# A change to a kernel

A Trainium2 kernel in raw Bass. Each change is traced through the code before it is run; then its result is given, and at the end why.

## The inputs

From the reference program:

~~~python
D_MODEL = 1024
BATCH = 1
SEQ = 512
DEPTH = 1
D_FF = 2816
D_PLE = 256
D_GMLP = D_MODEL
N_SGU_GROUPS = 4
CHUNK = 128
D_POOL = D_MODEL
POOL_WINDOWS = (2, 4, 8, 16)
N_POOL_GROUPS = len(POOL_WINDOWS)
D_IN = 2 * D_GMLP + D_POOL + 2 * D_MODEL
EPS = 1e-6
PLE_DIM = 256
D_MIX = D_MODEL
HEAD_DIM = 64
RMS_EPS = 1e-6
CONV_W = D_MIX // 4
CONV_K = 3
NSA_HEADS = 6
NSA_KV_HEADS = 2
NSA_GROUP = NSA_HEADS // NSA_KV_HEADS
NSA_W = NSA_HEADS * HEAD_DIM
NSA_KV_W = NSA_KV_HEADS * HEAD_DIM
CMP_BLOCK = 32
CMP_STRIDE = 16
SLC_BLOCK = 64
SLC_TOPK = 16
WIN = 512
Q_BLOCK = 128
FORCE_SCORE = 1e4
DIL_PAIRS = ((128, 1), (512, 4), (2048, 16))
DIL_HEADS_PER_PAIR = 2
DIL_HEADS = DIL_HEADS_PER_PAIR * len(DIL_PAIRS)
DIL_W = DIL_HEADS * HEAD_DIM
DIL_BLOCK = 128
IN_SIZES = ((CONV_W,) * 4
            + (NSA_W,) + (NSA_KV_W,) * 6
            + (NSA_HEADS * 3, NSA_W)
            + (DIL_W,) * 4)
D_IN_2 = sum(IN_SIZES)
_drawn_inputs = setup_inputs
def setup_inputs(seed=0):
    out = dict(first_inputs(seed))
    for name, value in second_inputs(seed + 1).items():
        if name != "x":
            out[name + "_2"] = value
    return out
def setup_inputs(seed=0):
    import zlib
    import numpy as np
    out = dict(_drawn_inputs(seed))
    spreads = {}
    factors = {'ffn1_pre_g': 4.346,
     'ffn1_post_g': 6.114,
     'mix_pre_g': 3.965,
     'sgu_norm_g': 23.774,
     'sgu_b': 8.0,
     'pool_scale': 6.094,
     'mix_post_g': 4.649,
     'ffn2_pre_g': 7.28,
     'ffn2_post_g': 8.0,
     'ple_pre_g': 8.0,
     'ple_post_g': 5.193,
     'norm_mix_2': 3.697,
     'conv_b_2': 34.098,
     'cmp_pe_2': 3.257,
     'p_2': 4.297,
     'w_ple_gate_2': 6.116,
     'w_ple_proj_2': 4.275}
    for name, (base, spread) in spreads.items():
        noise = np.random.default_rng([zlib.crc32(name.encode()), seed]).standard_normal(out[name].shape)
        drawn = base * np.exp(spread * noise) if base else spread * noise
        out[name] = __import__('jax').numpy.asarray(drawn.astype(out[name].dtype))
    for name, factor in factors.items():
        out[name] = (out[name] * factor).astype(out[name].dtype)
    return out
~~~

## The kernel

This version passes the check below. Parts that the changes do not touch are left out, as marked.

~~~python
from contextlib import ExitStack
import concourse.bass as bass
from concourse import mybir
F32 = mybir.dt.float32
F32R = mybir.dt.float32r
BF16 = mybir.dt.bfloat16
ALU = mybir.AluOpType
ACT = mybir.ActivationFunctionType
AX = mybir.AxisListType.X
T = 512
D = 1024
KD = D // 128
NEG = -1.0e30
HUGE = 3.0e38
# ... lines 15 to 23 left out
    def event(self, key, by=1):
        self.n += by
        self.at[key] = self.n
        return self.sem, by
class Idle:
    def then_inc(self, sem, by):
        return self
class Engine:
    def __init__(self, e):
        self.e, self.met = e, {}
    def wait_ge(self, signal, key):
        if self.e and self.met.get(signal, 0) < signal.at[key]:
            self.met[signal] = signal.at[key]
            self.e.wait_ge(signal.sem, signal.at[key])
    def matmul(self, out, lhs, rhs, start, stop):
        return self.e.matmul(out, lhs, rhs, start=start, stop=stop) if self.e else Idle()
    def transpose(self, *a):
        return self.e.transpose(*a) if self.e else Idle()
    def activation(self, *a, **kw):
        return self.e.activation(*a, **kw) if self.e else Idle()
    def tensor_copy(self, *a):
        return self.e.tensor_copy(*a) if self.e else Idle()
# ... lines 46 to 49 left out
    def tensor_scalar(self, *a):
        return self.e.tensor_scalar(*a) if self.e else Idle()
    def tensor_reduce(self, *a, **kw):
        return self.e.tensor_reduce(*a, **kw) if self.e else Idle()
    def tensor_tensor_reduce(self, *a, **kw):
        return self.e.tensor_tensor_reduce(*a, **kw) if self.e else Idle()
    def reciprocal(self, *a):
        return self.e.reciprocal(*a) if self.e else Idle()
# ... lines 58 to 77 left out
def two_blocks(nc, A, out):
    ctx = ExitStack()
    with ctx:
        base, top = 16512, 229344
        place = {"at": base}
# ... lines 83 to 112 left out
        ident, _ = sb("ident", [128, 128], F32)
# ... lines 114 to 123 left out
        gates, _ = sb("gates", [128, 4, 18], F32)
# ... lines 125 to 145 left out
        qn = at("qn", [128, 3, T], F32, bh_o)
        kvn = at("kvn", [128, 4, T], F32, bh_o + 6144)
# ... lines 148 to 164 left out
        ptr = at("ptr", [128, 2, T], F32, f_o)
        prb = at("prb", [128, 4, T], F32, f_o + 4096)
        stat = at("stat", [128, 256], F32, f_o + 14336)
# ... lines 168 to 173 left out
        G = [ctx.enter_context(nc.psum_tensor(f"G{i}", [128, T], F32)) for i in range(4)]
        X = [ctx.enter_context(nc.psum_tensor(f"X{i}", [128, T], F32)) for i in range(4)]
# ... lines 176 to 194 left out
        score_done, p_turned, o_done = signal("score_done"), signal("p_turned"), signal("o_done")
        cmp_done = signal("cmp_done")
        w_hi, x_hi, squared, rooted = signal("w_hi"), signal("x_hi"), signal("squared"), signal("rooted")
        diag_act, activated, taken, exp_done = signal("diag_act"), signal("activated"), signal("taken"), signal("exp_done")
        pt_act, od_done, normed_act = signal("pt_act"), signal("od_done"), signal("normed_act")
        w_lo, x_lo, h_done, f_scaled = signal("w_lo"), signal("x_lo"), signal("h_done"), signal("f_scaled")
        r_done, diag_dve, rpre_done, mixed = signal("r_done"), signal("diag_dve"), signal("rpre_done"), signal("mixed")
        pt_dve, normed_dve = signal("pt_dve"), signal("normed_dve")
        scaled, h_summed = signal("scaled"), signal("h_summed")
        stored, nm_done, p_scaled = signal("stored"), signal("nm_done"), signal("p_scaled")
# ... lines 205 to 208 left out
        def add_units(group, pieces_of, nk, wid, ends):
            first = len(units)
# ... lines 211 to 232 left out
        def halves(name, w, nk, c0=0, cs=(0, 1)):
# ... lines 234 to 265 left out
        for r_ in range(3):
# ... lines 267 to 269 left out
        for r_ in range(3):
# ... lines 271 to 314 left out
        def tiles_of(hi, lo, key, n=KD, first=0):
            return [(hi[:, first + k, :], lo[:, first + k, :], (key, k)) for k in range(n)]
# ... lines 317 to 323 left out
        def along(group, tiles, ahead, background=None, pumps=(), hooks=None, leave=0):
            first, nk, _ = plan[group]
            for u in range(0, nk - 2 * leave, 2):
                ahead(first + u // 2)
                for ti in range(tiles):
                    if ti in pumps:
                        pump(background)
                    if hooks and (u, ti) in hooks:
                        hooks[u, ti]()
# ... lines 333 to 343 stand in the diff
            o = 28 * (n // 3) + 14 * j + n % 3 if n < DIL else 112 + 4 * (n - DIL) + j
            return stat[:, o:o + 1]
        def den_of(n, j):
            o = 28 * (n // 3) + 14 * j + 3 + n % 3 if n < DIL else 114 + 4 * (n - DIL) + j
            return stat[:, o:o + 1]
        def prob(n, j):
# ... lines 350 to 362 stand in the diff
        POST_OF = {x: st for st, x in BOUNDARY.items()}
        def ft(i, c):
            return ftok[:, i, c * 512:(c + 1) * 512]
        def part(k, half):
            return hs[k][:, half * 256:(half + 1) * 256]
# ... lines 368 to 370 left out
        def kept(i, c):
            return (stored if i % 2 else taken, ("h", i, c))
        def tensor(pe):
# ... lines 374 to 377 left out
            def gemm(group, x, tiles, by_token=False, order=None, pumps=(), hooks=None, ks=None, head=False, tail=False, banks=G, by_k=False):
                first, nk, wid = plan[group]
                order = order or list(range(tiles))
                chunks = [[u] for u in range(0, nk, 2)]
                if head:
                    chunks[0:2] = [[0, 2]]
                if tail:
                    chunks[-2:] = [[nk - 4, nk - 2]]
                if by_k:
                    del chunks[0:2]
                    for u in range(4):
                        n, kk = first + u // 2, u % 2
                        hi, lo, key = x[u]
                        for wi, xv in ((0, hi), (1, hi), (0, lo)):
                            pe.wait_ge(w_lo if wi else w_hi, n if kk else (n, "half"))
                            ready(x_lo if xv is lo else x_hi, key, None)
                            for m in order:
                                w = parts_of(n)[wi][:, kk * wid + m * 128:kk * wid + (m + 1) * 128]
                                t = pe.matmul(G[m][:, 0:T], w, xv, u == 0 and wi == 0 and xv is hi, False)
# ... lines 397 to 400 left out
                for chunk in chunks:
                    halves_ = (0, 1) if len(chunk) == 2 and not by_token else (None,)
                    parts = [(m, half) for half in halves_ for m in order]
                    for pi, (m, half) in enumerate(parts):
                        for u in chunk:
# ... lines 406 to 408 left out
                            for kk in range(kn):
# ... lines 410 to 416 left out
                                for wi, xv in ((0, hi), (1, hi), (0, lo)):
# ... lines 418 to 423 left out
                                    else:
                                        c0, c1 = (0, T) if half is None else (256 * half, 256 * half + 256)
# ... lines 426 to 451 left out
            def turn(k):
# ... lines 453 to 486 left out
            def prepare():
# ... lines 488 to 491 left out
                pe.wait_ge(const, "ident")
                pe.transpose(X[2][:, 0:96], rows[:, :], ident[0:96, 0:96]).then_inc(*prep_mm.event("cols"))
# ... lines 494 to 523 left out
            pe.wait_ge(const, "ident")
            fill(2)
            pe.wait_ge(g_in, "g")
            pe.transpose(X[2][:, 0:8], rows[0:8, :], ident[0:8, 0:8]).then_inc(*prep_mm.event("g"))
# ... lines 528 to 602 left out
            def embed(p, load):
                for k in range(2):
# ... lines 605 to 607 left out
                    for i in range(4):
                        t = pe.transpose(X[3][:, i * 128:(i + 1) * 128], prow[:, i, k * 128:(k + 1) * 128], ident[:, :])
# ... lines 610 to 617 left out
            for i in range(4):
                for c in range(2):
                    n = plan["pp", c][0]
                    bank = G[(2 * i + c) % 4]
# ... lines 622 to 638 left out
            gemm(("dv",), XT["x4"], 4, by_token=True, head=True, hooks=head_hooks("p4", True, {}))
            g_free[0:3] = [[(h_done, ("x4", 2 * b + 1, 1))] for b in range(1, 4)]
            gemm(("dq",), XT["x4"], 3, banks=X[1:], hooks=pre_hooks("s4"))
            g_free[:] = [[(taken, ("dv", i))] for i in range(4)]
            gemm(("dk",), XT["x4"], 3)
# ... lines 644 to 660 stand in the diff
            def turn_p(n):
# ... lines 662 to 669 stand in the diff
                        pe.wait_ge(*copied(n - 1, j))
                    pe.wait_ge(p_scaled, (n, j))
                    for b in range(blocks(n)):
                        t = pe.transpose(t_bank(n, j)[:, b * 128:(b + 1) * 128], prob(n, j)[:, b * 128:(b + 1) * 128], ident[:, :])
                    t.then_inc(*p_turned.event((n, j)))
            def dilated():
                def scores(n):
                    i, gi = pairs_dil[n]
                    pe.wait_ge(stored, ("dq", gi))
                    pe.wait_ge(stored, ("dk", gi))
                    score(n, i, 0 if gi else 128 * max(i - 1, 0), dq[:, gi, :], dk[:, gi, :])
                def weigh(n):
                    i, gi = pairs_dil[n]
                    bank = G[3] if i % 2 else X[3]
                    if gi == 0:
                        if i == 0:
                            pe.wait_ge(scaled, ("p", 1))
                        elif i == 1:
                            pe.wait_ge(scaled, ("vg", 3))
                        else:
                            pe.wait_ge(od_done, i - 2)
                    nb = blocks(n)
                    pe.wait_ge(*copied(n, 0))
                    pe.wait_ge(*copied(n, 1))
                    for b in range(nb):
                        kt = i + 1 - nb + b
                        for j in range(2):
                            t = pe.matmul(bank[64 * j:64 * j + 64, gi * 128:gi * 128 + 128],
                                          dv[:, kt, 128 * gi + 64 * j:128 * gi + 64 * j + 64],
                                          ptr[:, j, b * 128:(b + 1) * 128], b == 0, b == nb - 1)
                    t.then_inc(*o_done.event(n))
                for n in range(4):
                    scores(n)
# ... lines 703 to 715 left out
            def turn_pe():
                pe.wait_ge(pe_in, "pe")
                pe.wait_ge(pt_dve, (DIL - 1, 1))
                pe.wait_ge(pt_act, (DIL - 1, 0))
# ... lines 720 to 723 left out
            def compress():
                pe.wait_ge(nm_done, (DIL - 1, 1))
# ... lines 726 to 728 left out
                def hidden(kv, l0, l1):
                    pe.wait_ge(mixed, ("blk", kv))
                    if kv:
                        pe.wait_ge(od_done, 2)
                    for l in range(l0, l1):
                        for g in range(2):
                            sl = slice(64 * g, 64 * g + 64)
                            to = 64 * (g ^ kv)
                            t = pe.matmul(X[3 * kv][to:to + 64, 0:31], w1s[sl, kv, l, :], (blk1 if kv else blk)[sl, :, l], l == 0, l == 31)
                    if l1 == 32:
                        t.then_inc(*cmp_done.event(("h", kv)))
                def coarse_scores(i0, i1):
                    for i in range(i0, i1):
                        for r_ in range(3):
                            pe.wait_ge(stored, ("q", r_))
                            for g in range(2):
                                v = X[g][:, 0:384].rearrange("p (a n) -> p a n", n=32)
                                sl = slice(64 * g, 64 * g + 64)
                                t = pe.matmul(v[:, i * 3 + r_, 0:31], qn[sl, r_, i * 128:(i + 1) * 128], kcs[sl, 0:31], True, True)
# ... lines 748 to 756 left out
                for g in range(2):
                    sl = slice(64 * g, 64 * g + 64)
# ... lines 759 to 765 left out
                for g in range(2):
                    sl = slice(64 - 64 * g, 128 - 64 * g)
                    if g:
                        pe.wait_ge(cmp_done, ("v", 0))
                    t = pe.matmul(X[2][0:31, 128 + 64 * g:192 + 64 * g], hcs[sl, 1, 0:31], w2s[sl, 1, :], True, True)
                    t.then_inc(*cmp_done.event(("v", g)))
                coarse_scores(2, 4)
# ... lines 773 to 783 stand in the diff
                        if r_:
                            pe.wait_ge(*((pt_dve, (DIL + 8 * r_ - 1, 1)) if g else (pt_act, (DIL + 8 * r_ - 1, 0))))
                        for i in range(4):
# ... lines 787 to 793 stand in the diff
                    if b == 0:
                        if i == 0:
                            pe.wait_ge(*((od_done, 3) if r_ == 1 else (od_done, 2) if r_ == 0 else (mixed, ("ob", 0))))
                        pe.wait_ge(mixed, "vcs")
# ... lines 798 to 827 stand in the diff
                yield from sparse()
            background.append(attention())
            gemm(("vg",), XT["x4"], 4, by_token=True, pumps=(1,))
            for t_no, (name, m, n) in enumerate(tiles_in):
                b = t_no % 2
                if t_no >= 2:
                    pe.wait_ge(stored, tiles_in[t_no - 2][0:2])
# ... lines 835 to 837 left out
                for k in range(KD):
                    hi, lo, _ = XT["x4"][k]
                    for wi, xv in ((0, hi), (1, hi), (0, lo)):
                        t = pe.matmul(G[b][:, :], (whi, wlo)[wi][:, n % SLOTS, k * 128:(k + 1) * 128], xv,
# ... lines 842 to 848 left out
            g_free[:] = [[(stored, tiles_in[-1 if m == len(tiles_in) % 2 - 1 or (m == 1 and len(tiles_in) % 2 == 0) else -2][0:2])]
                         for m in range(2)] + [[(pt_dve, (PAIRS - 1, 1))], [(mixed, ("ob", 1))]]
# ... lines 851 to 855 left out
            def to_token(i, c):
                if c:
                    pe.wait_ge(*kept(i, 0))
                elif i < 2:
                    pe.wait_ge(exp_done, (PAIRS - 1, 1))
                elif i == 2:
                    pe.wait_ge(pt_act, (PAIRS - 1, 0))
# ... lines 863 to 872 left out
            def gates(blocks_):
                first = plan["pg2", 1][0]
# ... lines 875 to 907 left out
        def scalar(act):
            background = []
            split = {"n": 0, "reach": 0}
            def split_hi():
# ... lines 912 to 919 left out
                act.activation(parts_of(n)[0][:, 0:size], raw[:, n % SLOTS, 0:size], ACT.Copy).then_inc(*w_hi.event(n))
# ... lines 921 to 923 left out
            def operand(x, k, src):
                hi, _, key = x[k]
                act.activation(hi, src, ACT.Copy).then_inc(*x_hi.event(key))
            def root_f(st, i, bias=None):
# ... lines 928 to 930 left out
                act.activation(rpost[:, i:i + 1], ss1[:, i:i + 1], ACT.Sqrt, bias=bias0[:, i:i + 1] if bias is None else bias,
                               scale=1.0 / D).then_inc(*rooted.event((st, i)))
# ... lines 933 to 938 left out
            def norm_f(st, i):
                act.wait_ge(r_done, (st, i))
                of = ftok[:, i, :] if st == "p4" else ft(i, 0)
                act.activation(of, of, ACT.Copy, scale=rpost[:, i:i + 1]).then_inc(*normed_act.event((st, i)))
            def cross(st, pre, gain, head, factor):
                x = XT[BOUNDARY[st]]
                key = BOUNDARY[st]
                first = plan[head][0]
                def take(k, half):
                    act.wait_ge(h_done, (key, k, half))
                    act.activation(x[k][0][:, half * 256:half * 256 + 256], part(k, half), ACT.Copy,
                                   scale=col(gain, k)).then_inc(*x_hi.event((key, k, half)))
# ... lines 951 to 993 left out
            def start_hi(k):
                act.wait_ge(h_done, ("x0", k))
                act.wait_ge(scaled, "g")
                act.activation(xh[:, k, :], hs[k], ACT.Copy, scale=col("ffn1_pre_g", k)).then_inc(*x_hi.event(("x0", k)))
            def root(st, key):
                act.wait_ge(sum_done, (st, key))
                act.activation(rtok[:, :], X[0][:, 0:4], ACT.Sqrt, bias=eps[:, 0:1], scale=1.0 / D).then_inc(*rooted.event(st))
# ... lines 1001 to 1072 left out
            for c in range(2):
                if c:
                    along(("v", c), 4, ahead)
                for i in range(4):
                    act.wait_ge(acc_done, (("v", c), i))
                    act.wait_ge(r_done, "s1")
                    act.activation(vtok[:, i, c * 512:(c + 1) * 512], G[i][:, :], ACT.Gelu_apprx_tanh,
                                   scale=rtok[:, i:i + 1]).then_inc(*activated.event(("v", i, c)))
# ... lines 1081 to 1096 left out
            def windows(c):
                def hi(j):
                    act.wait_ge(mixed, ("diff", j))
                    act.activation(bh[:, j, :], diff[:, j, :], ACT.Copy).then_inc(*x_hi.event(("diff", j)))
                for m in range(4):
# ... lines 1102 to 1104 left out
                    else:
                        act.wait_ge(poolw_in, "poolw")
                        act.wait_ge(squared, ("p1", 1, 3))
                        act.activation(poolw_hi[m // 2][:, m % 2, :], poolw[:, m, :, :].rearrange("p k c -> p (k c)"),
                                       ACT.Copy).then_inc(*w_hi.event(("poolw", m)))
# ... lines 1110 to 1113 left out
            def pooled(gi):
                for n in range(2):
# ... lines 1116 to 1121 left out
                    act.activation(s, X[2 + n][:, :], ACT.Copy, scale=col("pool_scale", di)).then_inc(*activated.event(("pool", di)))
# ... lines 1123 to 1166 left out
            def gate_by_token(c, i, dst):
                act.wait_ge(acc_done, (("pg", c), i))
                act.wait_ge(r_done, "s3")
                act.activation(dst, G[i][:, :], ACT.Sigmoid, scale=rtok[:, i:i + 1]).then_inc(*activated.event(("pg", c, i)))
# ... lines 1171 to 1189 left out
            def take_dv():
                for i in range(4):
                    act.wait_ge(acc_done, (("dv",), i))
                    act.wait_ge(r_done, "s4")
                    act.activation(dv[:, i, :], G[i][:, 0:384], ACT.Copy, scale=rtok[:, i:i + 1]).then_inc(*taken.event(("dv", i)))
# ... lines 1195 to 1197 left out
            def score(n):
                for j in range(2):
                    act.wait_ge(nm_done, (n, j))
                    act.activation(prob(n, j), prob(n, j), ACT.Exp, bias=nm_of(n, j), scale=-1.0,
                                   accum_out=den_of(n, j)).then_inc(*exp_done.event((n, j)))
            def turn_p(n):
                act.wait_ge(p_turned, (n, 1 if n < 6 else 0))
                if n:
                    act.wait_ge(o_done, n - 1)
                nk = blocks(n) * 128
                if n < 6:
                    both = X[2][:, :].rearrange("p (j t) -> p j t", j=2)[:, :, 0:nk]
                    act.activation(ptr[:, :, 0:nk], both, ACT.Copy).then_inc(*pt_act.event((n, 0)))
                else:
                    act.activation(ptr[:, 0, 0:nk], t_bank(n, 0), ACT.Copy).then_inc(*pt_act.event((n, 0)))
            def sigmoid_exp(dst, src, key):
                act.activation(dst, src, ACT.Exp, scale=-1.0).then_inc(*exp_done.event(key))
            def dilated():
                def combine(i):
                    act.wait_ge(nm_done, ("all", i))
# ... lines 1218 to 1220 left out
                    t.then_inc(*exp_done.event(("w", i)))
                def weigh(n):
                    i, gi = pairs_dil[n]
                    if gi == 2:
                        act.wait_ge(o_done, n)
                        bank = G[3] if i % 2 else X[3]
                        act.activation(odil[:, :, i * 128:(i + 1) * 128], bank[:, 0:384].rearrange("p (g t) -> p g t", g=3),
                                       ACT.Copy).then_inc(*od_done.event(i))
# ... lines 1229 to 1234 left out
                for n in range(DIL):
                    turn_p(n)
                    if n % 3 == 2 and n < 9:
                        combine(n // 3 + 1)
                    if n + 4 < DIL:
                        score(n + 4)
                    yield
                    yield
                    weigh(n)
            def compress():
# ... lines 1245 to 1254 left out
                act.activation(pcmp[:, :, 0:31], pcmp[:, :, 0:31], ACT.Exp).then_inc(*exp_done.event("cmp"))
                yield
                yield
            def sparse():
                def coarse(r_):
                    act.wait_ge(const, "zeros")
                    for g in range(2):
                        act.wait_ge(p_turned, ("c", r_, g))
                        if r_:
                            act.wait_ge(o_done, DIL + 8 * r_ - 2)
                        act.activation(sq_t[0:31, g, :], (G[2] if g else X[2])[0:31, :],
                                       ACT.Copy).then_inc(*pt_act.event(("c", r_, g)))
                def weigh(n):
                    r_, i, b = pairs_sp[n - DIL]
# ... lines 1269 to 1289 stand in the diff
                yield from sparse()
            background.append(attention())
            def take_vg(i):
                act.wait_ge(acc_done, (("vg",), i))
                act.activation(vnt[:, i, :], G[i][:, 0:256], ACT.Copy, scale=rtok[:, i:i + 1]).then_inc(*taken.event(("vg", i)))
# ... lines 1295 to 1301 left out
            sigmoid_exp(gates[:, :, :], gates[:, :, :], "gates")
            for name, m, n in tiles_in:
# ... lines 1304 to 1307 left out
                if (name, m) == ("nz", 2):
                    for r_ in range(3):
                        act.wait_ge(stored, ("nz", r_))
                        act.activation(acts[r_], nz[:, r_, :], ACT.Tanh).then_inc(*activated.event(("nz", r_)))
                if (name, m) == ("z", 1):
                    for j in range(2):
                        act.wait_ge(stored, ("z", j))
# ... lines 1315 to 1319 left out
                if (name, m) == ("dz", 2):
                    for j in range(3):
                        act.wait_ge(stored, ("dz", j))
# ... lines 1323 to 1334 left out
            def keep_h(i, c):
                act.wait_ge(turned, ("h", i, c))
                act.activation(ft(i, c), X[i][:, :], ACT.Copy).then_inc(*taken.event(("h", i, c)))
# ... lines 1338 to 1345 left out
            def root_out(i):
                act.wait_ge(scaled, ("fin", "bias3" if i == 3 else "bias"))
                act.wait_ge(squared, ("fin", 1, i))
                act.activation(rpost[:, i:i + 1], ss1[:, i:i + 1], ACT.Sqrt, bias=bias0[:, i:i + 1],
                               scale=1.0 / D).then_inc(*rooted.event(("fin", i)))
            def norm_out(i):
                act.wait_ge(r_done, ("fin", i))
                act.wait_ge(scaled, ("out", i))
                act.activation(ft(i, 0), ft(i, 0), ACT.Copy, scale=rpost[:, i:i + 1]).then_inc(*activated.event(("out", i)))
            first = plan["pg2", 0][0]
# ... lines 1356 to 1400 left out
        def vector(dve):
# ... lines 1402 to 1423 left out
            def turn(k):
                dve.wait_ge(turned, k)
                dve.tensor_copy(hs[k], X[k % 2][:, :]).then_inc(*h_done.event(("x0", k)))
            def inverse(st, src=None):
                dve.wait_ge(rooted, st)
                r = lnr if st == "ln" else rtok
                dve.reciprocal(r[:, :], r[:, :]).then_inc(*r_done.event(st))
# ... lines 1431 to 1437 left out
            def factor_f(st, i):
                dve.wait_ge(rooted, (st, i))
                dve.reciprocal(rpost[:, i:i + 1], rpost[:, i:i + 1]).then_inc(*r_done.event((st, i)))
# ... lines 1441 to 1445 left out
            def cross(st, pre, post_gain, gain, head, evict):
                key = BOUNDARY[st]
                x = XT[key]
                first = plan[head][0]
# ... lines 1450 to 1661 left out
            for c in range(2):
                along(("u", c), 4, ahead, background, (1, 3))
                drain(background)
                for m in range(4):
# ... lines 1666 to 1669 left out
                    dve.tensor_tensor(acts[m], G[m][:, :], rpre[:, :], ALU.mult).then_inc(*scaled.event(("u", 4 * c + m)))
# ... lines 1671 to 1708 left out
            for c in range(2):
# ... lines 1710 to 1712 left out
                for m in range(4):
# ... lines 1714 to 1716 left out
                    dve.tensor_tensor(cpad[:, m, 16:528], G[m][:, :], rpre[:, :], ALU.mult).then_inc(*scaled.event(("c", 4 * c + m)))
                background.append(windows(c))
            def gate(name, st, c, pumps):
                along((name, c), 4, ahead, background, pumps)
                for m in range(4):
                    dve.wait_ge(acc_done, ((name, c), m))
                    dve.tensor_tensor(acts[m], G[m][:, :], rpre[:, :], ALU.mult).then_inc(*scaled.event((name, 4 * c + m)))
            for c in range(2):
# ... lines 1725 to 1729 left out
                for m in range(4):
                    dve.wait_ge(activated, ("ga", 4 * c + m))
                    dve.wait_ge(acc_done, (("oa", c), m))
                    dve.tensor_tensor(fs[4 * c + m], G[m][:, :], acts[m], ALU.mult).then_inc(*mixed.event(("ya", 4 * c + m)))
            for c in range(2):
                gate("gb", "s1", c, (1, 3))
                along(("ob", c), 4, ahead)
                for m in range(4):
                    dve.wait_ge(activated, ("gb", 4 * c + m))
                    dve.wait_ge(acc_done, (("ob", c), m))
                    dve.tensor_tensor(tmps[m], G[m][:, :], acts[m], ALU.mult).then_inc(*mixed.event(("yb", 4 * c + m)))
                for m in range(4):
                    operand(AT["y"], 4 * c + m, tmps[m])
            def evict_wo(c, i):
                dve.wait_ge(acc_done, (("wo", c), i))
                dve.wait_ge(gated_done, ("y", KD - 1))
                dve.tensor_copy(ft(i, c), G[i][:, :]).then_inc(*f_scaled.event(("wo", c, i)))
# ... lines 1747 to 1761 left out
            def evict_pg(i):
                for c, gate_ in ((0, acts[i]), (1, gate1[:, i, :])):
                    dve.wait_ge(activated, ("pg", c, i))
                    dve.wait_ge(acc_done, (("pp", c), i))
                    dve.tensor_tensor(ft(i, c), G[(2 * i + c) % 4][:, :], gate_, ALU.mult).then_inc(*f_scaled.event(("pg", i, c)))
# ... lines 1767 to 1770 left out
            for name, dst, by, banks in (("dq", dq, 0.125, X[1:]), ("dk", dk, 1.0, G)):
                along((name,), 3, ahead, hooks={(2, 2): lambda: inverse("s4"), (6, 0): take_factors} if name == "dq" else None)
                for m in range(3):
                    dve.wait_ge(acc_done, ((name,), m))
                    dve.wait_ge(rpre_done, "s4")
                    dve.scalar_tensor_tensor(dst[:, m, :], banks[m][:, :], by, rpre[:, :], ALU.mult,
                                             ALU.mult).then_inc(*stored.event((name, m)))
            def score(n):
                for j in range(2):
                    dve.wait_ge(score_done, (n, j))
                    if n == 0:
                        dve.wait_ge(const, "stat")
# ... lines 1783 to 1794 stand in the diff
                    return
                dve.wait_ge(p_turned, (n, 1))
                if n:
                    dve.wait_ge(o_done, n - 1)
                dve.tensor_copy(ptr[:, 1, 0:blocks(n) * 128], t_bank(n, 1)).then_inc(*pt_dve.event((n, 1)))
            def sigmoid_of(dst, key):
                dve.wait_ge(exp_done, key)
                dve.tensor_scalar(dst, dst, 1.0, None, ALU.add).then_inc(*mixed.event((key, "plus")))
                dve.wait_ge(mixed, (key, "plus"))
                dve.reciprocal(dst, dst).then_inc(*mixed.event((key, "inverse")))
                dve.wait_ge(mixed, (key, "inverse"))
            def dilated():
                def combine(i):
                    nm, den, w, dw, low, r_ = (group_stat(i, o, n) for o, n in ((0, 3), (3, 3), (6, 3), (9, 3), (12, 1), (13, 1)))
                    dve.wait_ge(nm_done, (3 * i + 2, 1))
                    dve.tensor_reduce(low, nm, AX, ALU.min).then_inc(*nm_done.event(("all", i)))
                    dve.wait_ge(exp_done, ("w", i))
                    dve.tensor_tensor(dw, den, w, ALU.mult).then_inc(*p_scaled.event(("dw", i)))
                    dve.wait_ge(p_scaled, ("dw", i))
                    dve.tensor_reduce(r_, dw, AX, ALU.add).then_inc(*p_scaled.event(("sum", i)))
                    dve.wait_ge(p_scaled, ("sum", i))
                    dve.reciprocal(r_, r_).then_inc(*p_scaled.event(("r", i)))
                    dve.wait_ge(p_scaled, ("r", i))
                    dve.tensor_tensor(w, w, r_.to_broadcast([128, 2, 3]), ALU.mult).then_inc(*p_scaled.event(("w", i)))
                    dve.wait_ge(p_scaled, ("w", i))
                    scale(3 * i)
                def scale(n):
                    i, gi = pairs_dil[n]
                    for j in range(2):
                        p = prob(n, j)
                        dve.tensor_scalar(p, p, group_stat(i, 6, 3)[:, j, gi:gi + 1], None,
                                          ALU.mult).then_inc(*p_scaled.event((n, j)))
                for n in range(4):
                    score(n)
# ... lines 1829 to 1846 left out
            def compress():
                for kv, dst in enumerate((blk, blk1)):
                    dve.wait_ge(stored, ("kv", kv))
                    src = kvn[:, kv, :]
                    span = bass.AP(tensor=src.tensor, offset=src.offset, ap=[list(src.ap[0]), [16, 31], [1, 32]])
                    dve.tensor_tensor(dst[:, :, :], span, pes[:, kv, :].unsqueeze(1).to_broadcast([128, 31, 32]),
                                      ALU.add).then_inc(*mixed.event(("blk", kv)))
                    yield
                def hidden(kv):
                    hid = hcs[:, kv, 0:31]
                    sigmoid_of(hid, ("hcs", kv))
                    dve.tensor_tensor(hid, X[3 * kv][:, 0:31], hid, ALU.mult).then_inc(*mixed.event(("hcs", kv)))
# ... lines 1859 to 1868 left out
                for g in range(2):
                    v = X[g][:, 0:384].rearrange("p (i r n) -> p i r n", i=4, r=3)
                    to = pcmp[:, :, :].rearrange("p (i g r) n -> p i g r n", i=4, g=2)
                    dve.wait_ge(cmp_done, ("s", g))
                    dve.tensor_tensor(to[:, :, g, :, 0:31], v[:, :, :, 0:31], mcmp[:, :, :].unsqueeze(2).to_broadcast([128, 4, 3, 31]),
# ... lines 1874 to 1884 left out
            def sparse():
                def finish():
                    pc, dn = pcmp[:, :, 0:31], pcs[:, 1, :]
                    gc = gates[:, :, :].rearrange("p i (n b) -> p (i n) b", b=3)[:, :, 0]
                    dve.wait_ge(exp_done, "cmp")
                    dve.tensor_reduce(dn, pc, AX, ALU.add).then_inc(*mixed.event("cmp_sum"))
                    dve.wait_ge(mixed, "cmp_sum")
                    dve.tensor_scalar(dn, dn, 1e-30, None, ALU.max).then_inc(*mixed.event("cmp_den"))
                    dve.wait_ge(mixed, "cmp_den")
                    dve.reciprocal(dn, dn).then_inc(*mixed.event("cmp_inv"))
                    dve.wait_ge(mixed, "cmp_inv")
                    dve.tensor_tensor(dn, dn, gc, ALU.mult).then_inc(*mixed.event("cmp_gate"))
# ... lines 1897 to 1913 stand in the diff
                        dve.wait_ge(o_done, n)
                        dve.wait_ge(mixed, ("nz", r_))
# ... lines 1916 to 1937 stand in the diff
                yield from sparse()
            background.append(attention())
            def take_gates(i):
                dve.wait_ge(taken, ("vg", i))
                dve.tensor_scalar(gates[:, i, :], G[i][:, 256:274], rtok[:, i:i + 1], None,
# ... lines 1943 to 1949 left out
            sigmoid_of(gates[:, :, :], "gates")
            nz_at = {("b", 0): 0, ("b", 1): 1, ("c", 0): 2}
            def conv(m, step):
                s, u, cv = acts[2 * m], cac[:, m, :], ccv[:, m, :]
                w = [cols[:, colat["conv_w_2"] + 2 * k + m:colat["conv_w_2"] + 2 * k + m + 1] for k in range(3)]
                if step == 0:
                    dve.wait_ge(stored, ("h", m))
                    dve.tensor_tensor(u, s, u, ALU.mult).then_inc(*mixed.event(("conv", m, 0)))
                elif step == 1:
                    dve.wait_ge(mixed, ("conv", m, 0))
                    dve.tensor_scalar(cv, u, w[2], col("conv_b_2", m), ALU.mult, ALU.add).then_inc(*mixed.event(("conv", m, 1)))
                elif step == 2:
# ... lines 1962 to 1968 left out
            for t_no, (name, m, n) in enumerate(tiles_in):
# ... lines 1970 to 1978 left out
                def store(dst, by=1.0):
                    dve.wait_ge(acc_done, ((name, m), 0))
                    dve.scalar_tensor_tensor(dst, G[t_no % 2][:, :], by, rpre[:, :], ALU.mult,
                                             ALU.mult).then_inc(*stored.event((name, m)))
# ... lines 1983 to 2018 left out
            for c in range(2):
                along(("out2", c), 4, ahead, background, (3,) if c else ())
                def onto(m):
                    j = 4 * c + m
                    dve.wait_ge(acc_done, (("out2", c), m))
                    dve.tensor_tensor(hs[j], G[m][:, :], hs[j], ALU.add).then_inc(*h_done.event(("x5", j)))
# ... lines 2025 to 2034 left out
            def keep_h(i, c):
                dve.wait_ge(turned, ("h", i, c))
                dve.tensor_copy(ft(i, c), X[i][:, :]).then_inc(*stored.event(("h", i, c)))
# ... lines 2038 to 2053 left out
            def norm_out(i):
                dve.wait_ge(rooted, ("fin", i))
                dve.reciprocal(rpost[:, i:i + 1], rpost[:, i:i + 1]).then_inc(*r_done.event(("fin", i)))
# ... lines 2057 to 2059 left out
            first = plan["pg2", 0][0]
# ... lines 2061 to 2236 left out
        def sync(sp):
            def send(j):
                got, nk, wid = units[j]
# ... lines 2240 to 2306 left out
    for i, (shape, dtype) in enumerate(_OUTS):
# ... lines 2308 to 2312 left out
~~~

## The check

Each version is built for the chip and then run in the instruction-level simulator with its race detector on. The run must end, and the outputs must be finite and agree with the reference within bounds. A version can fail by a data race, a semaphore race, a deadlock, NaN or inf, wrong values, a read of memory that it has not written, or a refusal by the build. The simulator fills memory that was never written with NaN and refuses most reads of bytes that still belong to an earlier tile. The race detector takes semaphore waits and drains, with what follows from them, as order. Queue order serves between TensorE's matmuls and transposes, except in the row-tile case below; on another engine it does not order a compute instruction's write after an earlier compute instruction's read, whatever the distance. It also counts as data races, when nothing orders them, two engines on one PSUM bank and 32-partition quadrant, reads included; two matmuls from different row tiles of one tiling mode into one bank and quadrant; and two Pool instructions in which different Q7 cores both read or both write the same 16 partitions, the cores being counted from each operand's start partition. A wait on an engine's compute instruction covers its earlier compute instructions. Most reads of SBUF or PSUM bytes last written under another tensor's name are refused, padding included.

## Change 1, to the kernel above

~~~diff
--- before.py
+++ after.py
@@ -333,11 +333,18 @@
         pairs_dil = [(i, gi) for i in range(4) for gi in range(3)]
         pairs_sp = [(r_, i, b) for r_ in range(3) for i in range(4) for b in range(2)]
         DIL, PAIRS = 12, 36
+        TURNS = [[DIL + 8 * r_ + p for p in turn] for r_ in range(3) for turn in ((0, 1), (2, 3), (4,), (5,), (6,), (7,))]
+        turn_no = {n: u for u, turn in enumerate(TURNS) for n in turn}
         def blocks(n):
             if n >= DIL:
                 return pairs_sp[n - DIL][1] + 1
             i, gi = pairs_dil[n]
             return (2 if i else 1) if gi == 0 else i + 1
+        def place(n):
+            o = (n - TURNS[turn_no[n]][0]) * blocks(n) * 128
+            return slice(o, o + blocks(n) * 128)
+        def width(u):
+            return place(TURNS[u][-1]).stop
         def group_stat(i, o, n):
             return stat[:, 28 * i:28 * i + 28].rearrange("p (j c) -> p j c", j=2)[:, :, o:o + n]
         def nm_of(n, j):
@@ -350,13 +357,13 @@
             if n < DIL:
                 s = 2 * (n % 4) + j
                 return (prb[:, s, :] if s < 4 else tmps[s - 4])[:, 0:blocks(n) * 128]
-            return prb[:, 2 * (n % 2) + j, 0:blocks(n) * 128]
+            return prb[:, 2 * (turn_no[n] % 2) + j, place(n)]
         def copied(n, j):
             return (pt_dve, (n, 1)) if j and n >= 6 else (pt_act, (n, 0))
         def t_bank(n, j):
             if n < 6:
                 return X[2][:, 256 * j:256 * j + blocks(n) * 128]
-            return (G[2] if j else X[2])[:, 0:blocks(n) * 128]
+            return (G[2] if j else X[2])[:, 0:blocks(n) * 128 if n < DIL else width(turn_no[n])]
         x0_after = {"s1": "s0", "s2": "s1", "s3": "s2", "s4": "s3"}
         BOUNDARY = {"p1": "x1", "p2": "x2", "p3": "x3", "p4": "x4"}
         HALVED = set(BOUNDARY.values())
@@ -644,17 +651,20 @@
             g_free[0:3] = [[(stored, ("dk", m))] for m in range(3)]
             def score(n, i, k0, q, k):
                 nk = (i + 1) * 128 - k0
+                o = 0 if n < DIL else place(n).start
                 for c0 in range(0, nk, 256):
                     c1 = min(c0 + 256, nk)
                     for j in range(2):
                         if c0 == 0 and n == 0:
                             pe.wait_ge(rooted, "s4")
                             pe.wait_ge(rpre_done, "s4")
+                        elif c0 == 0 and n > DIL and o == 0:
+                            pe.wait_ge(nm_done, (TURNS[turn_no[n] - 1][-1], j))
                         elif c0 == 0 and n == DIL:
                             pe.wait_ge(mixed, ("cmp", j))
-                        elif c0 == 0:
+                        elif c0 == 0 and n < DIL:
                             pe.wait_ge(nm_done, (n - 1, j))
-                        t = pe.matmul(X[j][:, c0:c1], q[64 * j:64 * j + 64, i * 128:(i + 1) * 128],
+                        t = pe.matmul(X[j][:, o + c0:o + c1], q[64 * j:64 * j + 64, i * 128:(i + 1) * 128],
                                       k[64 * j:64 * j + 64, k0 + c0:k0 + c1], True, True)
                         if c1 == nk:
                             t.then_inc(*score_done.event((n, j)))
@@ -662,8 +672,6 @@
                 for j in range(2):
                     if n == 0:
                         pe.wait_ge(scaled, ("p", 1))
-                    elif n >= DIL and pairs_sp[n - DIL][1:] == (0, 0):
-                        pe.wait_ge(pt_act, ("c", pairs_sp[n - DIL][0], j))
                     else:
                         if n == 6:
                             pe.wait_ge(scaled, ("vg", 2))
@@ -773,11 +781,24 @@
                 yield
                 yield
             def sparse():
-                def scores(n):
-                    r_, i, b = pairs_sp[n - DIL]
-                    pe.wait_ge(stored, ("q", r_))
-                    pe.wait_ge(stored, ("kv", 2 + b))
-                    score(n, i, 0, qn[:, r_, :], kvn[:, 2 + b, :])
+                def scores(u):
+                    for n in TURNS[u]:
+                        r_, i, b = pairs_sp[n - DIL]
+                        pe.wait_ge(stored, ("q", r_))
+                        pe.wait_ge(stored, ("kv", 2 + b))
+                        score(n, i, 0, qn[:, r_, :], kvn[:, 2 + b, :])
+                def turn_sp(u):
+                    for j in range(2):
+                        if u % 6 == 0:
+                            pe.wait_ge(pt_act, ("c", u // 6, j))
+                        else:
+                            pe.wait_ge(*copied(TURNS[u - 1][-1], j))
+                        for n in TURNS[u]:
+                            pe.wait_ge(p_scaled, (n, j))
+                            to = (G[2] if j else X[2])[:, place(n)]
+                            for b in range(blocks(n)):
+                                t = pe.transpose(to[:, b * 128:(b + 1) * 128], prob(n, j)[:, b * 128:(b + 1) * 128], ident[:, :])
+                        t.then_inc(*p_turned.event((TURNS[u][-1], j)))
                 def coarse(r_):
                     pe.wait_ge(p_scaled, "cmp")
                     for g in range(2):
@@ -787,7 +808,10 @@
                             t = pe.transpose((G[2] if g else X[2])[0:31, i * 128:(i + 1) * 128],
                                              pcmp[:, i * 6 + g * 3 + r_, 0:31], ident[:, :])
                         t.then_inc(*p_turned.event(("c", r_, g)))
-                def weigh(n):
+                def weigh(u):
+                    for n in TURNS[u]:
+                        weigh_pair(n, TURNS[u][-1])
+                def weigh_pair(n, last):
                     r_, i, b = pairs_sp[n - DIL]
                     bank = G[3] if r_ % 2 else X[3]
                     o = [bank[64 * g:64 * g + 64, i * 128:(i + 1) * 128] for g in range(2)]
@@ -798,30 +822,32 @@
                         for g in range(2):
                             pe.wait_ge(pt_act, ("c", r_, g))
                             pe.matmul(o[g], vcs[:, 64 * g:64 * g + 64], sq_t[:, g, i * 128:(i + 1) * 128], True, False)
-                    pe.wait_ge(*copied(n, 0))
-                    pe.wait_ge(*copied(n, 1))
+                    pe.wait_ge(*copied(last, 0))
+                    pe.wait_ge(*copied(last, 1))
                     for k in range(i + 1):
+                        c = place(n).start + k * 128
                         for g in range(2):
                             t = pe.matmul(o[g], vnt[:, k, 128 * b + 64 * g:128 * b + 64 * g + 64],
-                                          ptr[:, g, k * 128:(k + 1) * 128], False, b == 1 and k == i)
-                    t.then_inc(*o_done.event(n))
-                scores(DIL)
-                yield
-                scores(DIL + 1)
+                                          ptr[:, g, c:c + 128], False, b == 1 and k == i)
+                    if n == last:
+                        t.then_inc(*o_done.event(n))
+                scores(0)
+                yield
+                scores(1)
                 yield
                 coarse(0)
                 yield
-                for n in range(DIL, PAIRS):
-                    if n > DIL:
-                        weigh(n - 1)
-                    if n + 2 < PAIRS:
-                        scores(n + 2)
-                    turn_p(n)
+                for u in range(len(TURNS)):
+                    if u:
+                        weigh(u - 1)
+                    if u + 2 < len(TURNS):
+                        scores(u + 2)
+                    turn_sp(u)
                     yield
-                    if n + 1 < PAIRS and pairs_sp[n + 1 - DIL][1:] == (0, 0):
-                        coarse(pairs_sp[n + 1 - DIL][0])
+                    if u + 1 < len(TURNS) and (u + 1) % 6 == 0:
+                        coarse((u + 1) // 6)
                     yield
-                weigh(PAIRS - 1)
+                weigh(len(TURNS) - 1)
             def attention():
                 yield from dilated()
                 yield from compress()
@@ -1269,21 +1295,29 @@
                     if i == 3 and b == 1:
                         act.wait_ge(mixed, ("ob", r_))
                         operand(AT["o"], 2 + r_, tmps[2])
-                score(DIL)
-                yield
-                score(DIL + 1)
+                def scores(u):
+                    for n in TURNS[u]:
+                        score(n)
+                def turn_sp(u):
+                    last = TURNS[u][-1]
+                    act.wait_ge(p_turned, (last, 0))
+                    act.wait_ge(o_done, TURNS[u][0] - 1)
+                    act.activation(ptr[:, 0, 0:width(u)], t_bank(last, 0), ACT.Copy).then_inc(*pt_act.event((last, 0)))
+                scores(0)
+                yield
+                scores(1)
                 yield
                 coarse(0)
                 yield
-                for n in range(DIL, PAIRS):
-                    turn_p(n)
-                    if n + 2 < PAIRS:
-                        score(n + 2)
+                for u in range(len(TURNS)):
+                    turn_sp(u)
+                    if u + 2 < len(TURNS):
+                        scores(u + 2)
                     yield
-                    if n + 1 < PAIRS and pairs_sp[n + 1 - DIL][1:] == (0, 0):
-                        coarse(pairs_sp[n + 1 - DIL][0])
+                    if u + 1 < len(TURNS) and (u + 1) % 6 == 0:
+                        coarse((u + 1) // 6)
                     yield
-                    weigh(n)
+                    weigh(TURNS[u][-1])
             def attention():
                 yield from dilated()
                 yield from compress()
@@ -1783,12 +1817,13 @@
                         dve.wait_ge(const, "masks")
                     if n < DIL and n >= 4:
                         dve.wait_ge(p_turned, (n - 4, j))
-                    elif n >= DIL + 2:
-                        dve.wait_ge(p_turned, (n - 2, j))
+                    elif n >= DIL and turn_no[n] >= 2:
+                        dve.wait_ge(p_turned, (TURNS[turn_no[n] - 2][-1], j))
                     nb = blocks(n)
+                    at_ = slice(0, nb * 128) if n < DIL else place(n)
                     mask = mcaus if n >= DIL else (mband, md4, md16)[pairs_dil[n][1]]
                     mask = mask[:, (2 if mask is mband else 4) - nb:, :].rearrange("p a c -> p (a c)")
-                    dve.tensor_tensor_reduce(prob(n, j), X[j][:, 0:nb * 128], mask, -1.0, HUGE, ALU.add, ALU.min,
+                    dve.tensor_tensor_reduce(prob(n, j), X[j][:, at_], mask, -1.0, HUGE, ALU.add, ALU.min,
                                              accum_out=nm_of(n, j)).then_inc(*nm_done.event((n, j)))
             def turn_p(n):
                 if n < 6:
@@ -1897,17 +1932,27 @@
                     dve.wait_ge(mixed, "cmp_gate")
                     dve.tensor_tensor(pc, pc, dn.unsqueeze(2).to_broadcast([128, 24, 31]),
                                       ALU.mult).then_inc(*p_scaled.event("cmp"))
-                def scale(n):
-                    r_, i, b = pairs_sp[n - DIL]
-                    den = stat[:, 114 + 4 * (n - DIL):116 + 4 * (n - DIL)]
-                    dve.wait_ge(exp_done, (n, 1))
-                    dve.reciprocal(den, den).then_inc(*p_scaled.event(("den", n)))
-                    dve.wait_ge(p_scaled, ("den", n))
+                def scale(u):
+                    first, last = TURNS[u][0], TURNS[u][-1]
+                    den = stat[:, 112 + 4 * (first - DIL):116 + 4 * (last - DIL)].rearrange("p (n c) -> p n c", c=4)[:, :, 2:4]
+                    dve.wait_ge(exp_done, (last, 1))
+                    dve.reciprocal(den, den).then_inc(*p_scaled.event(("den", u)))
+                    dve.wait_ge(p_scaled, ("den", u))
                     for g in range(2):
-                        o = (g * 3 + r_) * 3 + 1 + b
-                        p = prob(n, g)
-                        dve.tensor_scalar(p, p, den_of(n, g), gates[:, i, o:o + 1], ALU.mult,
-                                          ALU.mult).then_inc(*p_scaled.event((n, g)))
+                        for n in TURNS[u]:
+                            r_, i, b = pairs_sp[n - DIL]
+                            o = (g * 3 + r_) * 3 + 1 + b
+                            p = prob(n, g)
+                            dve.tensor_scalar(p, p, den_of(n, g), gates[:, i, o:o + 1], ALU.mult,
+                                              ALU.mult).then_inc(*p_scaled.event((n, g)))
+                def scores(u):
+                    for n in TURNS[u]:
+                        score(n)
+                def turn_sp(u):
+                    last = TURNS[u][-1]
+                    dve.wait_ge(p_turned, (last, 1))
+                    dve.wait_ge(o_done, TURNS[u][0] - 1)
+                    dve.tensor_copy(ptr[:, 1, 0:width(u)], t_bank(last, 1)).then_inc(*pt_dve.event((last, 1)))
                 def weigh(n):
                     r_, i, b = pairs_sp[n - DIL]
                     if i == 3 and b == 1:
@@ -1916,22 +1961,22 @@
                         dve.tensor_tensor(tmps[2], (G[3] if r_ % 2 else X[3])[:, :], nz[:, r_, :],
                                           ALU.mult).then_inc(*mixed.event(("ob", r_)))
                         operand(AT["o"], 2 + r_, tmps[2])
-                score(DIL)
+                scores(0)
                 yield
                 finish()
-                score(DIL + 1)
-                scale(DIL)
-                yield
-                yield
-                for n in range(DIL, PAIRS):
-                    turn_p(n)
-                    if n + 1 < PAIRS:
-                        scale(n + 1)
-                    if n + 2 < PAIRS:
-                        score(n + 2)
+                scores(1)
+                scale(0)
+                yield
+                yield
+                for u in range(len(TURNS)):
+                    turn_sp(u)
+                    if u + 1 < len(TURNS):
+                        scale(u + 1)
+                    if u + 2 < len(TURNS):
+                        scores(u + 2)
                     yield
                     yield
-                    weigh(n)
+                    weigh(TURNS[u][-1])
             def attention():
                 yield from dilated()
                 yield from compress()
~~~

### Trace

1. Hunks in order.
 - Helpers: `TURNS` groups the 24 sparse pairs into 18 turns. `turn_no`, `place(n)` and `width(u)` are added. `place` rebinds the earlier dict `place = {"at": base}`.
 - `prob`/`t_bank`: the sparse `prb` slot is now chosen by turn parity, with a column range. The bank width is the turn's.
 - PE `score`: writes X[j] at offset `o`; the waits on `nm_done` are rearranged.
 - PE `turn_p`: the sparse branch is removed.
 - PE sparse: `scores(u)`, `turn_sp(u)`, `weigh(u)`. `o_done` and `p_turned` are signalled once per turn.
 - ACT sparse: the exps of a turn, and one copy of X[2] to `ptr[:,0]` per turn.
 - DVE `score`: a turn-based `p_turned` wait, and X[j] read through `at_`.
 - DVE sparse: one reciprocal per turn, scales per pair, one copy of G[2] to `ptr[:,1]`, and a loop over turns.

2. Numbers. For r_=0 the turns are (12,13), (14,15), (16), (17), (18), (19); turn 6 is (20,21) and turn 17 is (35). `blocks` is i+1, so 12 and 13 have 1 block: `place` gives 0:128 and 128:256. 14 and 15 have 2 blocks: 0:256 and 256:512. 16 and 17 give 0:384; 18 and 19 give 0:512. Nothing exceeds 512 fp32 columns, which is one 2 KiB bank.

3. Does rebinding `place` break allocation? The printed allocations (`sb("ident"...)`, `at("prb"...)`, the PSUM tensors) all run before the new `def`. The body of `sb` and any later allocation are left out, so nothing printed shows a failure.

4. The `prb` slots. Slot `2 * (turn_no[n] % 2) + j` is 512 columns wide (`prb` is [128,4,T]). Turn 2 reuses turn 0's slot; DVE waits `p_turned` of `TURNS[turn_no[n] - 2][-1]`, and `turn_sp` signals that after both pairs' transposes. The reuse is ordered.

5. X[j] between turns. For n=14, `o == 0` and `n > DIL`, so PE waits `nm_done` of (13, j), the last read of turn 0. For n=16 it waits (15, j). For n=12 it waits `mixed`, ("cmp", j). Reuse across turns is closed by these lines.

6. X[j] inside a turn. For n=13, `o` is 128, so the `o == 0` branch is skipped. `n == DIL` is false and the last branch now needs `n < DIL`. No wait on `nm_done` remains. Before the change, n=13 waited for `nm_done` (12, j). Question: can PE write X[0][:,128:256] while DVE reads X[0][:,0:128]?

7. PE order for turn 0: matmul X[0] cols 0:128, which increments `score_done` (12,0); X[1] cols 0:128, (12,1); then X[0] cols 128:256, (13,0); X[1] cols 128:256, (13,1). DVE's `scores(0)` calls `score(12)` first, whose wait is `dve.wait_ge(score_done, (n, j))` with (12,0). That covers only PE's work up to the first matmul. DVE then runs `tensor_tensor_reduce` on X[0][:,0:128] while PE may run the (13,0) matmul into the same bank and all four quadrants. The columns are disjoint, but the Trainium skill's PSUM page states that two engines in one bank and quadrant collide even at disjoint columns.

8. Could another wait order the two? Before (13,0), PE waits `stored` of ("q", 0) and ("kv", 3). DVE's `scores(0)` has no yield between pairs, and these are inputs of `score(13)` itself, so they cannot be signals issued after DVE's read in `score(12)`. The wait `mixed` ("cmp", 1) before (12,1) comes from DVE's compress stage, also ahead of `score(12)`. On the DVE side the `p_turned` branch needs `turn_no[n] >= 2`, which is false for turn 0. Nothing orders the read against the write in either direction.

9. Later two-pair turns. For turn 6, n=20 on DVE waits `p_turned` of turn 4. PE in loop step u=4 issues `scores(6)` and then `turn_sp(4)`, so that wait covers both pairs' score matmuls of turn 6. The same holds for turns 7, 12 and 13, which makes them ordered. Step 6's suspicion is therefore limited to turns 0 and 1.

10. Turn 1: PE writes X[0] 0:256 for n=14, then X[0] 256:512 for n=15 with no wait on DVE. DVE runs `finish()` and then `score(14)`, waiting (14,0) only. `finish()` opens with `exp_done` "cmp", an ACT signal from compress, which does not cover the n=15 matmul. DVE may reach its read late enough to miss the overlap in time, but no semaphore says so. This is a second unordered pair.

11. Transposed banks. `turn_sp` on PE waits for the previous turn's copies (`copied(TURNS[u - 1][-1], j)`), or for `pt_act` ("c", ...) when u % 6 is 0. ACT and DVE wait `p_turned` (last, j), which follows all transposes into that bank. For turn 1 the two pairs fill X[2] 0:512 before the copy starts. No collision arises here.

12. `ptr` reuse. ACT and DVE wait `o_done` of `TURNS[u][0] - 1`: u=0 gives 11 (the dilated event) and u=1 gives 13, the key `weigh_pair` signals when `n == last`. `coarse` on ACT waits `DIL + 8 * r_ - 2`: 18 for r_=1 and 26 for r_=2, both single turns, so the keys exist.

13. The denominators. For turn 0, `stat` 112:120 regrouped as (2,4) with `[:, :, 2:4]` selects 114, 115, 118, 119, exactly `den_of(12)` and `den_of(13)`. `exp_done` (13,1) follows all four ACT exps, so these bytes are written. The reciprocal is an ordinary strided SBUF operation.

14. Deadlock check at u=1. PE runs `weigh(0)` (copies of turn 0), `scores(3)` (`nm_done` of 16, from DVE at its u=0 step) and `turn_sp(1)` (`p_scaled` of 14 and 15, from DVE's u=0 step). DVE's `scores(2)` at u=0 needs `p_turned` of turn 0, which PE issues without needing it. At the end `weigh(17)` signals `o_done` 35. No cycle appears.

15. Weighing. Values, addresses and signal keys trace correctly. The grouped pairs of turns 0 and 1 lost the `nm_done` wait that kept PE out of X[j] while DVE reads it. Turn 0 is met first: PE's (13,0) matmul into X[0] against DVE's reduce for (12,0). The missing order does not depend on schedule, so a reported PSUM bank conflict is the forecast.

Verdict before the run: it fails with a data race (chance of passing: 6 in 100).

### Result

The version failed with a data race.

~~~text
PsumBankConflict: PSUM bank conflict (core 0): DVE READ(X0) and the earlier PE WRITE(X0) both use PSUM bank 4, partitions 0-31, and nothing orders them: the earlier instruction is PE instruction #6124 and engine DVE is only synchronized with PE instructions through #6122.
Prior Instruction I-12384 :  PE Matmult out=[dt.float32@X0_set+128:[[512, 128], [1, 128]]] in=[dt.float32@kvn_98_set+1536:[[2048, 64], [1, 128]], dt.float32@qn_97_set:[[1536, 64], [1, 128]]] start_tensor_calc=True stop_tensor_calc=True tile_size=(64, 128) tile_position=(0, 0)  update:S[score_done]++1
Current Instruction I-2921 : DVE TENSOR_TENSOR_REDUCE_ADD_MIN wait:S[score_done]>=25 out=[dt.float32@prb_117_set:[[2048, 128], [1, 128]], dt.float32@stat_118_set+112:[[256, 128], [1, 1]]] in=[dt.float32@X0_set:[[512, 128], [1, 128]], dt.bfloat16@mcaus_70_set+384:[[512, 128], [1, 128]], 300000000000000000000000000000000000000, -1] isa_opcode=174 verify=True op_name=TENSOR_TENSOR_REDUCE_ADD_MIN rd1_en=True subdim=0 shape=CustomDveShape.TTSS imm2=0.0 row=1 perf_max=0 stateful=False 
~~~

## Trying a fix

Steps 6 to 8 and 10 found it: PE #6124, the +128 write of X0, is the (13,0) matmul; DVE's wait `score_done` >= 25 is (12,0), reaching only #6122. DVE must wait for the turn's last score in X[j], which keeps the grouping and covers turn 1.

~~~diff
--- before.py
+++ after.py
@@ -1812,5 +1812,5 @@
             def score(n):
                 for j in range(2):
-                    dve.wait_ge(score_done, (n, j))
+                    dve.wait_ge(score_done, (n if n < DIL else TURNS[turn_no[n]][-1], j))
                     if n == 0:
                         dve.wait_ge(const, "stat")
~~~

Both reads of X[j] in a turn now follow its last write there, and the next turn's write still waits for `nm_done` of the last pair. PE waits for no DVE read inside a turn, so the later wait closes no cycle. The risk left is the shorter background: 18 turns reach the second and third groups earlier, and the left-out order of `tiles_in` may not have their inputs stored. That is less likely than a pass. Chance of passing: 80 in 100.

The patched version passed the check.

The run confirms that the wait closes the reported conflict; the patched version was not run on a chip. The patch cures the fault: in turns 0 and 1 it gives up the overlap of DVE's first read of X[j] with PE's second write there, and the grouping stays. The forecast's doubt about `tiles_in` guessed at left-out lines, and the run met no deadlock there. The printed lines show no other place to mend.

## Why change 1 failed

The rule comes from the Trainium skill's PSUM page: two engines may not touch one bank and 32-partition quadrant at once, even at disjoint columns. The checker enforces it as required order. In the kernel before the change, the `nm_done` (n - 1, j) wait protected the bank.

A run on a chip could go wrong: that page measures `PSUM_COLLISION`, status 1004 and wrong read data for such overlaps. This kernel on a chip: not run.

The trace in hindsight. The forecast of the trace was right, by the real cause. Steps 6 and 7 decided it.

Step 10's second pair, n=14 read against n=15 written, follows from the printed lines but was not reached by the failing run. The patched version orders it by the same line.

Step 3 rests partly on left-out lines; the build reaching simulation settles that doubt about `place`. The patched version, with the rest of the change unaltered, passed the check, which bears out the conclusions of steps 11 to 14 for the simulator.

To carry over. When several matmul groups are packed into one PSUM bank and a per-group wait is dropped, check that each read is ordered against every write of the other engine into that bank and quadrant, and not just against the write of the columns it reads. Either the reader waits for the later write, or the later write waits for the read.
